# A change to a kernel

A Trainium2 kernel in raw Bass for eight cores. Each change is traced through the code before it is run; then its result is given, and at the end why.

## The inputs

From the reference program:

~~~python
D_MODEL = 1024
BATCH = 1
SEQ = 2048
DEPTH = 1
CHUNK = 64
N_MIXERS = 4
EXPAND = 2
D_INNER = EXPAND * D_MODEL
EPS = 1e-6
CONV_K = 31
FOX_HEAD_DIM = 128
FOX_HEADS = D_INNER // FOX_HEAD_DIM
QUERY_BLOCK = 128
GLA_HEADS = 4
GLA_KEY_DIM = D_INNER // 2
GLA_DK = GLA_KEY_DIM // GLA_HEADS
GLA_DV = D_INNER // GLA_HEADS
GLA_GATE_RANK = 16
GLA_GATE_NORM = 16.0
LRU_CONV_K = 4
LRU_BLOCKS = 16
LRU_BLOCK_W = D_INNER // LRU_BLOCKS
LRU_C = 8.0
kernel_name = "hybrid_interleaved_conv_fox_gla_rglru"
_drawn_inputs = setup_inputs
def setup_inputs(seed: int = 0) -> dict:
    key = jax.random.key(seed)
    ks = iter(jax.random.split(key, 40))
    f32 = jnp.float32
    def nrm(shape, scale):
        return jax.random.normal(next(ks), shape, f32) * scale
    def gain(shape):
        return 1.0 + nrm(shape, 0.01)
    n0, n1, n2, n3 = _count(0), _count(1), _count(2), _count(3)
    E, D = D_INNER, D_MODEL
    a0 = jax.random.uniform(next(ks), (n3, E), f32, 0.9, 0.999)
    s = a0 ** (1.0 / LRU_C)
    lam = jnp.log(s) - jnp.log1p(-s)
    return {
        "x": nrm((BATCH, SEQ, D), 1.0),
        "norm_g": gain((DEPTH, D)),
        "final_g": gain((D,)),
        "conv_w_in": nrm((n0, D, 3 * E), D ** -0.5),
        "conv_w_dw": nrm((n0, CONV_K, E), CONV_K ** -0.5),
        "conv_b_dw": nrm((n0, E), 0.02),
        "conv_ln_g": gain((n0, E)),
        "conv_ln_b": nrm((n0, E), 0.02),
        "conv_w_out": nrm((n0, E, D), E ** -0.5),
        "fox_w_in": nrm((n1, D, 4 * E + FOX_HEADS), D ** -0.5),
        "fox_b_f": 2.0 + nrm((n1, FOX_HEADS), 0.5),
        "fox_w_out": nrm((n1, E, D), E ** -0.5),
        "gla_w_in": nrm((n2, D, 2 * GLA_KEY_DIM + 2 * E), D ** -0.5),
        "gla_w_g1": nrm((n2, D, GLA_GATE_RANK), D ** -0.5),
        "gla_w_g2": nrm((n2, GLA_GATE_RANK, GLA_KEY_DIM), GLA_GATE_RANK ** -0.5),
        "gla_b_g": nrm((n2, GLA_KEY_DIM), 0.02),
        "gla_gn_g": gain((n2, GLA_DV)),
        "gla_w_out": nrm((n2, E, D), E ** -0.5),
        "lru_w_in": nrm((n3, D, 2 * E), D ** -0.5),
        "lru_w_conv": nrm((n3, LRU_CONV_K, E), LRU_CONV_K ** -0.5),
        "lru_b_conv": nrm((n3, E), 0.02),
        "lru_w_a": nrm((n3, LRU_BLOCKS, LRU_BLOCK_W, LRU_BLOCK_W), LRU_BLOCK_W ** -0.5),
        "lru_b_a": nrm((n3, E), 0.02),
        "lru_w_x": nrm((n3, LRU_BLOCKS, LRU_BLOCK_W, LRU_BLOCK_W), LRU_BLOCK_W ** -0.5),
        "lru_b_x": nrm((n3, E), 0.02),
        "lru_lam": lam,
        "lru_w_out": nrm((n3, E, D), E ** -0.5),
    }
def setup_inputs(seed=0):
    import zlib
    import numpy as np
    out = dict(_drawn_inputs(seed))
    spreads = {}
    factors = {'norm_g': 24.663,
     'final_g': 200.0,
     'conv_b_dw': 46.43,
     'conv_ln_g': 200.0,
     'conv_ln_b': 129.333}
    for name, (base, spread) in spreads.items():
        noise = np.random.default_rng([zlib.crc32(name.encode()), seed]).standard_normal(out[name].shape)
        drawn = base * np.exp(spread * noise) if base else spread * noise
        out[name] = __import__('jax').numpy.asarray(drawn.astype(out[name].dtype))
    for name, factor in factors.items():
        out[name] = (out[name] * factor).astype(out[name].dtype)
    return out
~~~

## The kernel

This version passes the check below. Parts that the changes do not touch are left out, as marked.

~~~python
from contextlib import ExitStack
import concourse.bass as bass
from concourse import mybir
CORES = 8
P = 128
SEQ = 2048
D = 1024
E = 2048
TAPS = 31
EPS = 1e-6
BLOCKS = E // P
PAIRS = BLOCKS // 2
KD = D // P
TOK = SEQ // CORES
TILES = TOK // P
PAD = 32
T = PAD + TOK
FIRST = PAD - (TAPS - 1)
X_PIECES = 4
KX = KD // X_PIECES
XC = 96
X_COLS = T // XC
BANK = 512
PART_A, PART_B, PART_G = 0, 1, 2
GATES_AFTER_PAIR = (0, 1, 1, 1, 1, 1, 1, 1)
ACT_TAPS = (14,) * 8
DVE_TAPS = tuple(TAPS - taps for taps in ACT_TAPS)
ADDS = tuple(taps // 2 for taps in ACT_TAPS)
ACT_STEP, DVE_STEP = 3.7, 3.7
LOOK = 6
HEAD_SPLITS = 3
RAW, SPLIT, PROD, PACC, SQ, UBANKS = 10, 5, 3, 6, 3, 4
BY_BLOCK = (0,)
LO_BY_DMA_FROM = 2
SPLIT_B = (3, 5, 7, 9, 11, 13, 15)
LATE = 3
RSTD_AT = 1, 1
OUT_FIRST = 3
SHIFT_PAIRS = 1
CENTER_PAIRS = 2
MERGE_AT = 8
TOTAL_PAIRS = 7
TOTALS_AT = (12, 16, 20)
SQUARES_AT = (1, 3, 5)
Y_GROUPS = [(0, 1), (1, 2)] + [(c, c + 2) for c in range(2, BLOCKS, 2)]
LAST_K = 4
Y_LO_1 = 10
WARM = 9, 5, 5, 4, 1
X_BC_K = 4
def chunk_order():
    order, gates = [(PART_G, 0)], iter(range(1, BLOCKS))
    for p in range(PAIRS):
        for blk in (2 * p, 2 * p + 1):
            order += [(PART_B, blk), (PART_A, blk)]
        order += [(PART_G, next(gates)) for _ in range(GATES_AFTER_PAIR[p])]
    return order + [(PART_G, blk) for blk in gates]
ORDER = chunk_order()
N_IN = len(ORDER)
N_ALL = N_IN + BLOCKS
AT = {chunk: i for i, chunk in enumerate(ORDER)}
def is_full(i):
    if i >= N_IN:
        return False
    kind, blk = ORDER[i]
    return kind == PART_G or kind == PART_B and blk not in SPLIT_B
FULL = [is_full(i) for i in range(N_ALL)]
RAW_GATES = 1 + sum(GATES_AFTER_PAIR[:PAIRS - 1])
def nth_split(i):
    return i - sum(FULL[:i])
SPLIT_CHUNKS = [i for i in range(N_ALL) if not FULL[i]]
def lo_on_dve(i):
    return i >= N_IN or ORDER[i][0] == PART_B or ORDER[i][1] < LO_BY_DMA_FROM
def nth_lo(i):
    return sum(lo_on_dve(j) == lo_on_dve(i) for j in SPLIT_CHUNKS if j < i)
def lo_slot_use(i):
    n = nth_split(i)
    return sum(not lo_on_dve(j) and (nth_split(j) - n) % SPLIT == 0 for j in SPLIT_CHUNKS if j < i) + 1
LAST_SPLIT_IN = max(i for i in SPLIT_CHUNKS if i < N_IN)
def out_after_y(g):
    return [k for k in (2 * g, 2 * g + 1) if OUT_FIRST <= k < BLOCKS]
TAP, MERGE, CENTER, TOTAL_C, TOTAL_S = "tap", "merge", "center", "total_c", "total_s"
def totals_at(p, n):
    steps = []
    if p == CENTER_PAIRS + 1 and n in TOTALS_AT:
        steps.append((TOTAL_C, TOTALS_AT.index(n)))
    if p > CENTER_PAIRS + 1 and p - 1 < TOTAL_PAIRS and n == TOTALS_AT[0]:
        steps.append((TOTAL_C, p - 1))
    if p == CENTER_PAIRS + 2 and n in SQUARES_AT:
        steps.append((TOTAL_S, SQUARES_AT.index(n)))
    if p > CENTER_PAIRS + 2 and p - 2 < TOTAL_PAIRS and n == SQUARES_AT[0]:
        steps.append((TOTAL_S, p - 2))
    return [(what, q, 0, side) for what, q in steps for side in range(2)]
def couples_of(p):
    if p in BY_BLOCK:
        return [(j, s) for s in range(2) for j in range(ADDS[p])]
    return [(j, s) for j in range(ADDS[p]) for s in range(2)]
def adds_of(p):
    if p in BY_BLOCK:
        return [(j, s) for s in range(2) for j in range(1, ADDS[p] + 1)]
    return [(j, 1) for j in range(1, ADDS[p] + 1)]
def add_side(p, s):
    return s if p in BY_BLOCK else 1
COUPLES = [(p, j, s) for p in range(PAIRS) for j, s in couples_of(p)]
COUPLE_AT = {couple: n for n, couple in enumerate(COUPLES)}
ADD_ORDER = [(p, j, s) for p in range(PAIRS) for j, s in adds_of(p)]
ADD_AT = {add: n for n, add in enumerate(ADD_ORDER)}
FILLS = [(p, j, s) for p, j, s in ADD_ORDER if j < ADDS[p]]
FILL_AT = {fill: n for n, fill in enumerate(FILLS)}
def conv_order():
    order = []
    for p in range(PAIRS):
        for n in range(2 * DVE_TAPS[p]):
            order.append((TAP, p, n // 2, n % 2))
            order += totals_at(p, n)
            if p and n == MERGE_AT:
                order += [(MERGE, p - 1, 0, side) for side in range(2)]
            if p == CENTER_PAIRS and n > MERGE_AT and (n - MERGE_AT) % 3 == 0 and (n - MERGE_AT) // 3 <= CENTER_PAIRS:
                order.append((CENTER, (n - MERGE_AT) // 3 - 1, 0, 0))
    return order + [(TOTAL_S, q, 0, side) for q in range(PAIRS - 2, TOTAL_PAIRS) for side in range(2)]
CONV = conv_order()
LAST_MERGES = [(MERGE, PAIRS - 1, 0, side) for side in range(2)]
TAPS_AND_MERGES = len(CONV)
CONV += LAST_MERGES
CONV_AT = {step: n for n, step in enumerate(CONV)}
def paced(count, budget, ready, fixed, cost):
    done, until, left = 0, [], 0.0
    for step in range(N_IN):
        left = min(left, 0.0) + budget - fixed(step)
        while done < count and left > 0 and ready(done) <= step:
            done, left = done + 1, left - cost
        until.append(done)
    return until
def split_next(step):
    return not FULL[step + LOOK] and lo_on_dve(step + LOOK)
def act_ready(n):
    p, _, s = COUPLES[n // 2]
    return AT[PART_A, 2 * p + add_side(p, s)] + (1 if p in (0, PAIRS - 1) else 2)
ACT_UNTIL = paced(2 * len(COUPLES), ACT_STEP, act_ready,
                  lambda i: 0.95 * (not FULL[i + LOOK]) * (1 if lo_on_dve(i + LOOK) else 2) + 0.28 * (ORDER[i][0] != PART_A), 0.41)
def adds_ready(products):
    done = 0
    while done < len(ADD_ORDER):
        p, j, side = ADD_ORDER[done]
        if 2 * COUPLE_AT[p, min(j, ADDS[p] - 1), side] + 2 > products:
            break
        done += 1
    return done
def dve_ready(n):
    what, p, _, _ = CONV[n]
    if what == MERGE:
        return next((i + 2 for i in range(N_IN) if ACT_UNTIL[i] >= 2 * COUPLE_AT[p, ADDS[p] - 1, 1] + 2), N_IN)
    return AT[PART_A, 2 * p + 1] + 1
DVE_UNTIL = paced(TAPS_AND_MERGES, DVE_STEP, dve_ready,
                  lambda i: 1.14 * split_next(i) + 0.37 * (ORDER[i][0] == PART_A), 0.40)
def step_of(n):
    return next((i for i in range(N_IN) if DVE_UNTIL[i] > n), N_IN)
def centered_at(p):
    return CONV_AT[(CENTER, p, 0, 0) if p < CENTER_PAIRS else (MERGE, p, 0, 1)]
SHIFT_STEP = step_of(CONV_AT[MERGE, SHIFT_PAIRS - 1, 0, 1]) + 1
SQUARE_STEP = [max(step_of(centered_at(p)) + 1, step_of(centered_at(0)) + 1 + p) for p in range(PAIRS)]
assert all(FULL[N_IN - LATE:N_IN]) and all(N_IN + k in SPLIT_CHUNKS for k in range(BLOCKS))
assert SHIFT_STEP + 2 <= step_of(CONV_AT[TAP, CENTER_PAIRS, 0, 0]) < N_IN
def conv_block_kernel(nc, xT, x_rows, ident_in, vec_in, w_dw, final_g, w_in, w_out, out):
    f32, f32r = mybir.dt.float32, mybir.dt.float32r
    ALU, ACT = mybir.AluOpType, mybir.ActivationFunctionType
    ctx = ExitStack()
    with ctx:
        base = 16512
        used = [base]
        def place(name, cols, dtype, at=None):
            if at is None:
                at = used[0]
                used[0] = at + 4 * cols
            return nc.alloc_sbuf_tensor_at(name, [P, cols], dtype, offset=at)
# ... lines 175 to 179 left out
        w_raw = place("w_raw", RAW * D, f32)
        w_hi = place("w_hi", SPLIT * D, f32r)
        w_lo = place("w_lo", SPLIT * D, f32r)
# ... lines 183 to 209 left out
        y_lo_2 = place("y_lo_2", (BLOCKS - Y_LO_1) * TOK, f32r, act_at)
        assert BLOCKS + Y_LO_1 <= 3 * KD * T // TOK and (BLOCKS - Y_LO_1) * TOK <= KD * T
        rows = place("rows", TILES * D, f32, v_at)
        fin_g = place("fin_g", D, f32, v_at + 4 * TILES * D)
        sq = place("sq", SQ * 2 * TOK, f32)
        var_bc = place("var_bc", TOK, f32)
        assert used[0] <= 229344, used[0]
# ... lines 217 to 220 left out
        u = [ctx.enter_context(nc.psum_tensor(f"u{n}", [P, BANK], f32)) for n in range(UBANKS)]
        acc = [ctx.enter_context(nc.psum_tensor(f"acc{n}", [P, BANK], f32)) for n in range(2)]
        bc_ps = ctx.enter_context(nc.psum_tensor("bc_ps", [P, BANK], f32))
        col_ps = ctx.enter_context(nc.psum_tensor("col_ps", [P, BANK], f32))
        shift, mean_bc, sq_bc = col_ps[:, 0:TOK], bc_ps[:, 0:TOK], bc_ps[:, TOK:2 * TOK]
        def part(t, n, size):
            return t[:, n * size:(n + 1) * size]
        def hk(t, k, lo=FIRST):
            return t[:, k * T + lo:(k + 1) * T]
        def stationary(t, i, k):
            at = (nth_split(i) % SPLIT) * D + k * P
            return t[:, at:at + P]
        def tap(c, k):
            return v[:, c * T + FIRST + k:c * T + FIRST + k + TOK]
        def weight(c, k):
            return wdw[:, c * TAPS + k:c * TAPS + k + 1]
        def blocks_in(t, g):
            lo, hi = Y_GROUPS[g]
            return t[:, lo * TOK:hi * TOK]
        def y_lo(lo, hi):
            if hi <= Y_LO_1:
                return y_lo_1[:, lo * TOK:hi * TOK]
            return y_lo_2[:, (lo - Y_LO_1) * TOK:(hi - Y_LO_1) * TOK]
        def blocks_of(t):
            return t.rearrange("p (c t) -> p c t", t=TOK)
        def over(ps, n):
            return ps.unsqueeze(1).broadcast_to([P, n, TOK])
        def sem(name):
            return ctx.enter_context(nc.semaphore(name))
        vec_in_sem, ident_loaded, wdw_in, fin_in = sem("vec_in"), sem("ident_in"), sem("wdw_in"), sem("fin_in")
        x_in = [sem(f"x_in{n}") for n in range(X_PIECES)]
        w_in_sem = [sem(f"w_in{n}") for n in range(RAW)]
        rows_in, rows_out = [sem(f"rows_in{n}") for n in range(TILES)], sem("rows_out")
        const_set, x_squared, x_added, x_folded = sem("const_set"), sem("x_squared"), sem("x_added"), sem("x_folded")
        x_col = sem("x_col")
        x_eps_set, x_rstd, x_diag, x_bc = sem("x_eps_set"), sem("x_rstd"), sem("x_diag"), sem("x_bc")
        x_gained, h_set, h_hi_set, h_lo_set = sem("x_gained"), sem("h_set"), sem("h_hi_set"), sem("h_lo_set")
        hi_set, neg_set, lo_set, mm_done = sem("hi_set"), sem("neg_set"), sem("lo_set"), sem("mm_done")
        lo_added = [sem(f"lo_added{n}") for n in range(SPLIT)]
        sig_ready, v_ready, gate_ready, raw_silu = sem("sig_ready"), sem("v_ready"), sem("gate_ready"), sem("raw_silu")
        first_gate = sem("first_gate")
        prod_ready, pool_added, tap_done = sem("prod_ready"), sem("pool_added"), sem("tap_done")
        conv_done, shift_bc, shift_set, centered = sem("conv_done"), sem("shift_bc"), sem("shift_set"), sem("centered")
        squared, sums_done, mean_sq = sem("squared"), sem("sums_done"), sem("mean_sq")
        total_c_set, total_s_set = sem("total_c_set"), sem("total_s_set")
        var_set, var_col = sem("var_set"), sem("var_col")
        v_eps_set, v_rstd, v_diag, v_bc = sem("v_eps_set"), sem("v_rstd"), sem("v_diag"), sem("v_bc")
        mean_off, scaled, swished, gated = sem("mean_off"), sem("scaled"), sem("swished"), sem("gated")
        y_hi_set, y_lo_set, out_done = sem("y_hi_set"), sem("y_lo_set"), sem("out_done")
        fin_scaled, summed, row_sq = sem("fin_scaled"), sem("summed"), sem("row_sq")
        row_eps_set, row_rstd, row_done = sem("row_eps_set"), sem("row_rstd"), sem("row_done")
        def wait_loaded(eng, i):
            eng.wait_ge(w_in_sem[i % RAW], 16 * (i // RAW + 1))
        def wait_lo(eng, i):
            if lo_on_dve(i):
                eng.wait_ge(lo_set, nth_lo(i) + 1)
            else:
                eng.wait_ge(lo_added[nth_split(i) % SPLIT], 16 * lo_slot_use(i))
        def wait_used(eng, i):
            eng.wait_ge(mm_done, i + 1)
        def wait_drained(eng, i):
            kind, blk = ORDER[i]
            eng.wait_ge({PART_A: v_ready, PART_B: sig_ready, PART_G: gate_ready}[kind], blk + 1)
        def free_split_slot(eng, i):
            n = nth_split(i)
            if n >= SPLIT:
                wait_used(eng, SPLIT_CHUNKS[n - SPLIT])
        def adds_through(p, j, side):
            return ADD_AT[p, j, side] + 1
        def taps_through(p, j, side):
            return 2 * sum(DVE_TAPS[:p]) + 2 * j + side + 1
        def wait_centered(eng, p):
            if p < CENTER_PAIRS:
                eng.wait_ge(centered, p + 1)
            else:
                eng.wait_ge(conv_done, 2 * p + 2)
        def source(i):
            if i < N_IN:
                kind, blk = ORDER[i]
                return w_in[kind * BLOCKS + blk]
            return w_out[i - N_IN]
        def wait_raw_free(eng, i):
            if FULL[i]:
                wait_used(eng, i)
            elif lo_on_dve(i):
                eng.wait_ge(lo_set, nth_lo(i) + 1)
            else:
                eng.wait_ge(neg_set, nth_lo(i) + 1)
        block = ctx.enter_context(nc.Block())
        @block.sync
        def _(sp):
            def load_w(i):
                if i >= RAW:
                    wait_raw_free(sp, i - RAW)
                sp.dma_start(part(w_raw, i % RAW, D), source(i)).then_inc(w_in_sem[i % RAW], 16)
            sp.dma_start(vec[:, :], vec_in).then_inc(vec_in_sem, 16)
            for n in range(X_PIECES):
                sp.dma_start(part(x_sb, n, KX * T), xT[n]).then_inc(x_in[n], 16)
            load_w(0)
            sp.dma_start(ident[:, :], ident_in).then_inc(ident_loaded, 16)
            load_w(1)
            sp.dma_start(wdw[:, :], w_dw).then_inc(wdw_in, 16)
            for i in range(2, N_ALL - LAST_K):
                load_w(i)
            sp.wait_ge(conv_done, BLOCKS)
            sp.dma_start(fin_g[:, :], final_g.partition_broadcast(P)).then_inc(fin_in, 16)
            for t in range(TILES):
                sp.dma_start(part(rows, t, D), x_rows[t * P:(t + 1) * P, :]).then_inc(rows_in[t], 16)
            for i in range(N_ALL - LAST_K, N_ALL):
                load_w(i)
            for t in range(TILES):
                for b in range(2):
                    sp.wait_ge(row_done, 2 * t + b + 1)
                    sp.dma_start(out[t * P:(t + 1) * P, b * BANK:(b + 1) * BANK],
                                 part(rows, 2 * t + b, BANK)).then_inc(rows_out, 16)
            sp.wait_ge(rows_out, 2 * TILES * 16)
        @block.scalar
        def _(act):
            def make_hi(i):
                if FULL[i]:
                    return
                wait_loaded(act, i)
                free_split_slot(act, i)
                nc.scalar.activation(part(w_hi, nth_split(i) % SPLIT, D), part(w_raw, i % RAW, D), ACT.Copy)\
                  .then_inc(hi_set, 1)
                if not lo_on_dve(i):
                    nc.scalar.activation(part(w_lo, nth_split(i) % SPLIT, D), part(w_raw, i % RAW, D), ACT.Copy,
                                         scale=-1.0).then_inc(neg_set, 1)
            def drain(i):
                kind, blk = ORDER[i]
                if kind == PART_A:
                    return
                act.wait_ge(mm_done, i + 1)
                if kind == PART_B:
                    if blk >= 2:
                        act.wait_ge(v_ready, blk - 1)
                    nc.scalar.activation(part(sig, blk % 2, T)[:, FIRST:T], u[i % UBANKS][:, FIRST:T], ACT.Sigmoid)\
                      .then_inc(sig_ready, 1)
                else:
                    nc.scalar.activation(part(gate, blk, TOK), u[i % UBANKS][:, 0:TOK],
                                         ACT.Copy if blk < RAW_GATES else ACT.Silu).then_inc(gate_ready, 1)
            def products(lo, hi):
                for r in range(lo, hi):
# ... lines 364 to 366 left out
                    if k == 0:
                        act.wait_ge(v_ready, c + 1)
                        if c >= PACC:
                            act.wait_ge(conv_done, c - PACC + 1)
                    if j == 0:
                        dst = part(pacc, c % PACC, 2 * TOK)
                    else:
                        fill = FILL_AT[p, j, add_side(p, s)]
                        if side == 0 and fill >= PROD and (p in BY_BLOCK or s == 0):
                            act.wait_ge(pool_added, adds_through(*FILLS[fill - PROD]))
                        dst = part(prod, 2 * (fill % PROD) + s, 2 * TOK)
                    dst = dst[:, side * TOK:(side + 1) * TOK]
# ... lines 379 to 381 left out
                    else:
                        nc.scalar.activation(dst, tap(c, k), ACT.Copy, scale=weight(c, k)).then_inc(prod_ready, 1)
            def square(p):
                wait_centered(act, p)
                if p >= SQ:
                    act.wait_ge(total_s_set, 2 * (p - SQ + 1))
                nc.scalar.activation(part(sq, p % SQ, 2 * TOK), part(conv, p, 2 * TOK), ACT.Square).then_inc(squared, 1)
            for n in range(X_PIECES):
                act.wait_ge(x_in[n], 16)
                nc.scalar.activation(part(x_sq, n, KX * T), part(x_sb, n, KX * T), ACT.Square).then_inc(x_squared, 1)
            for i in range(HEAD_SPLITS):
                make_hi(i)
            for n in range(X_PIECES):
                act.wait_ge(h_set, n + 1)
                nc.scalar.activation(part(h_hi, n, KX * T), part(h, n, KX * T), ACT.Copy).then_inc(h_hi_set, 1)
            for i in range(HEAD_SPLITS, LOOK):
                make_hi(i)
            act.wait_ge(wdw_in, 16)
            for i in range(N_IN - LATE):
                if i:
# ... lines 402 to 405 left out
                if i == SHIFT_STEP + 1:
                    act.wait_ge(shift_bc, 1)
                    nc.scalar.activation(shift, bc_ps[:, 0:TOK], ACT.Copy).then_inc(shift_set, 1)
                for p in range(PAIRS):
                    if SQUARE_STEP[p] == i:
# ... lines 411 to 416 left out
            make_hi(N_IN + 1)
            act.wait_ge(sums_done, 1)
            nc.scalar.activation(msq[:, :], bc_ps[:, 0:TOK], ACT.Square).then_inc(mean_sq, 1)
            act.wait_ge(gate_ready, RAW_GATES)
            act.wait_ge(first_gate, 1)
            nc.scalar.activation(gate[:, 0:RAW_GATES * TOK], gate[:, 0:RAW_GATES * TOK], ACT.Silu).then_inc(raw_silu, 1)
            act.wait_ge(var_col, TILES)
            act.wait_ge(v_rstd, 1)
            for t in range(TILES):
                nc.scalar.activation(diag[:, t * P:(t + 1) * P], ident[:, :], ACT.Copy, scale=v_r[:, t:t + 1])\
# ... lines 427 to 429 left out
            def swish(g):
                act.wait_ge(scaled, g + 1)
                for c in range(*Y_GROUPS[g]):
                    nc.scalar.activation(part(conv, c, TOK), part(conv, c, TOK), ACT.Silu,
                                         scale=lng[:, c:c + 1], bias=lnb[:, c:c + 1]).then_inc(swished, 1)
            def split_y(g):
                act.wait_ge(gated, g + 1)
                if g == 0:
                    wait_used(act, LAST_SPLIT_IN)
                nc.scalar.activation(blocks_in(y_hi, g), blocks_in(conv, g), ACT.Copy).then_inc(y_hi_set, 1)
            swish(0)
            for g in range(len(Y_GROUPS)):
# ... lines 442 to 448 left out
            for t in range(TILES):
                for b in range(2):
                    act.wait_ge(summed, 2 * t + b + 1)
                    nc.scalar.activation(u[2 * t + b][:, :], part(rows, 2 * t + b, BANK), ACT.Square,
                                         accum_out=row_ss[:, 2 * t + b:2 * t + b + 1]).then_inc(row_sq, 1)
        @block.vector
        def _(dve):
            def make_lo(i):
                if FULL[i] or not lo_on_dve(i):
                    return
                dve.wait_ge(hi_set, nth_split(i) + 1)
                slot = nth_split(i) % SPLIT
                nc.vector.tensor_tensor(part(w_lo, slot, D), part(w_raw, i % RAW, D),
                                        part(w_hi, slot, D).bitcast(f32), ALU.subtract).then_inc(lo_set, 1)
            def glu(i):
                kind, blk = ORDER[i]
                if kind != PART_A:
                    return
                dve.wait_ge(mm_done, i + 1)
                dve.wait_ge(sig_ready, blk + 1)
                nc.vector.tensor_tensor(part(v, blk, T)[:, FIRST:T], u[i % UBANKS][:, FIRST:T],
                                        part(sig, blk % 2, T)[:, FIRST:T], ALU.mult).then_inc(v_ready, 1)
            def conv_steps(lo, hi):
                for what, p, j, side in CONV[lo:hi]:
                    c = 2 * p + side
                    if what == TAP:
                        conv_tap(p, j, side, c)
                    elif what == MERGE:
                        dve.wait_ge(pool_added, adds_through(p, ADDS[p], add_side(p, side)))
                        dve.wait_ge(tap_done, taps_through(p, DVE_TAPS[p] - 1, side))
                        nc.vector.tensor_tensor(part(conv, c, TOK), dve_sum(p, side),
                                                part(pacc, c % PACC, 2 * TOK)[:, 0:TOK], ALU.add).then_inc(conv_done, 1)
                    elif what == TOTAL_C:
                        wait_centered(dve, p)
                        add_total(mean_bc, all_c, part(conv, c, TOK), c, total_c_set)
                    elif what == TOTAL_S:
                        dve.wait_ge(squared, p + 1)
                        add_total(sq_bc, all_s, part(sq, 2 * (p % SQ) + side, TOK), c, total_s_set)
                    else:
                        dve.wait_ge(shift_set, 1)
                        dve.wait_ge(conv_done, 2 * p + 2)
                        piece = blocks_of(part(conv, p, 2 * TOK))
                        nc.vector.tensor_tensor(piece, piece, over(shift, 2), ALU.subtract).then_inc(centered, 1)
            def add_total(total, all_of, piece, c, done):
                if c == 0:
                    nc.vector.tensor_scalar(total, piece, 1.0, None, op0=ALU.mult).then_inc(done, 1)
                    return
                dve.wait_ge(done, c)
                nc.vector.tensor_tensor(total if c < 2 * TOTAL_PAIRS - 1 else all_of[:, :], total, piece, ALU.add)\
                  .then_inc(done, 1)
            def dve_sum(p, side):
                return part(acc[side], p % 2, TOK)
            def conv_tap(p, j, side, c):
# ... lines 502 to 510 left out
                elif j == 0:
                    dve.wait_ge(shift_set, 1)
                    nc.vector.scalar_tensor_tensor(out=a, in0=tap(c, k), scalar=weight(c, k), in1=shift,
                                                   op0=ALU.mult, op1=ALU.subtract).then_inc(tap_done, 1)
                else:
                    nc.vector.scalar_tensor_tensor(out=a, in0=tap(c, k),
# ... lines 517 to 550 left out
            for n in range(X_PIECES):
                dve.wait_ge(h_hi_set, n + 1)
                nc.vector.tensor_tensor(part(h_lo, n, KX * T), part(h, n, KX * T),
                                        part(h_hi, n, KX * T).bitcast(f32), ALU.subtract).then_inc(h_lo_set, 1)
            for i in range(HEAD_SPLITS, LOOK):
                make_lo(i)
# ... lines 557 to 571 left out
            dve.wait_ge(mean_sq, 1)
            nc.vector.tensor_tensor(var_bc[:, :], sq_bc, msq[:, :], ALU.subtract).then_inc(var_set, 1)
            dve.wait_ge(var_set, 1)
            for t in range(TILES):
# ... lines 576 to 578 left out
            dve.wait_ge(var_col, TILES)
            nc.vector.tensor_scalar(v_eps, v_var, EPS, None, op0=ALU.add).then_inc(v_eps_set, 1)
            def take_mean_off(g):
                piece, n = blocks_of(blocks_in(conv, g)), Y_GROUPS[g][1] - Y_GROUPS[g][0]
                nc.vector.tensor_tensor(piece, piece, over(bc_ps[:, 0:TOK], n), ALU.subtract).then_inc(mean_off, 1)
            def scale(g):
                piece, n = blocks_of(blocks_in(conv, g)), Y_GROUPS[g][1] - Y_GROUPS[g][0]
                dve.wait_ge(mean_off, g + 1)
                nc.vector.tensor_tensor(piece, piece, over(col_ps[:, 0:TOK], n), ALU.mult).then_inc(scaled, 1)
            def apply_gate(g):
                hi = Y_GROUPS[g][1]
                dve.wait_ge(swished, hi)
                dve.wait_ge(raw_silu, 1)
                dve.wait_ge(gate_ready, max(hi, RAW_GATES))
                nc.vector.tensor_tensor(blocks_in(conv, g), blocks_in(conv, g), blocks_in(gate, g), ALU.mult)\
                  .then_inc(gated, 1)
            def split_y(g):
                dve.wait_ge(y_hi_set, g + 1)
                lo, hi = Y_GROUPS[g]
                if lo >= Y_LO_1:
                    wait_used(dve, N_IN - 1)
                nc.vector.tensor_tensor(y_lo(lo, hi), blocks_in(conv, g), blocks_in(y_hi, g).bitcast(f32),
                                        ALU.subtract).then_inc(y_lo_set, 1)
            for g in range(4):
                take_mean_off(g)
# ... lines 604 to 618 left out
            for t in range(TILES):
                dve.wait_ge(rows_in[t], 16)
                for b in range(2):
                    dve.wait_ge(out_done, 2 * t + b + 1)
                    nc.vector.tensor_tensor(part(rows, 2 * t + b, BANK), u[2 * t + b][:, :], part(rows, 2 * t + b, BANK),
                                            ALU.add).then_inc(summed, 1)
                dve.wait_ge(row_sq, 2 * t + 2)
                nc.vector.tensor_scalar(row_eps[:, t:t + 1], row_ss[:, 2 * t:2 * t + 1], row_ss[:, 2 * t + 1:2 * t + 2],
                                        float(D) * EPS, op0=ALU.add, op1=ALU.add).then_inc(row_eps_set, 1)
                dve.wait_ge(row_rstd, t + 1)
                dve.wait_ge(fin_scaled, 1)
# ... lines 630 to 635 left out
        def _(pool):
            pool.wait_ge(vec_in_sem, 16)
            for k in range(KD):
                if k % KX == 0:
                    pool.wait_ge(x_in[k // KX], 16)
                nc.gpsimd.tensor_scalar(part(xg, k, T), part(x_sb, k, T), nrm[:, k:k + 1], 1.0,
                                        op0=ALU.mult, op1=ALU.mult).then_inc(x_gained, 1)
            pool.wait_ge(const_set, 1)
            pool.wait_ge(x_eps_set, 1)
            nc.gpsimd.tensor_tensor(x_r, x_eps, half4[0:XC, 0:X_COLS], ALU.pow).then_inc(x_rstd, 1)
            def add_lo(i):
                if FULL[i] or lo_on_dve(i):
                    return
                pool.wait_ge(neg_set, nth_lo(i) + 1)
                slot = nth_split(i) % SPLIT
                pool.dma_start(part(w_lo, slot, D), source(i), accum_op=ALU.add).then_inc(lo_added[slot], 16)
            def add_products(lo, hi):
                for n in range(lo, hi):
                    p, j, side = ADD_ORDER[n]
                    first = side if p in BY_BLOCK else 0
                    at = ((2 * p + first) % PACC) * 2 * TOK
                    total = pacc[:, at:at + (side - first + 1) * 2 * TOK]
                    if j < ADDS[p]:
                        pool.wait_ge(prod_ready, 2 * COUPLE_AT[p, j, side] + 2)
                        if j > 1:
                            pool.wait_ge(pool_added, adds_through(p, j - 1, side))
                        at = (2 * (FILL_AT[p, j, side] % PROD) + first) * 2 * TOK
                        nc.gpsimd.tensor_tensor(total, total, prod[:, at:at + (side - first + 1) * 2 * TOK], ALU.add)\
                          .then_inc(pool_added, 1)
                    else:
                        pool.wait_ge(pool_added, adds_through(p, ADDS[p] - 1, side))
                        halves = total.rearrange("p (s h t) -> p s h t", h=2, t=TOK)
                        nc.gpsimd.tensor_tensor(halves[:, :, 0, :], halves[:, :, 0, :], halves[:, :, 1, :], ALU.add)\
                          .then_inc(pool_added, 1)
            for i in range(N_IN):
                if i + LOOK < N_IN:
                    add_lo(i + LOOK)
                add_products(adds_ready(ACT_UNTIL[i - 1]) if i else 0, adds_ready(ACT_UNTIL[i]))
            add_products(adds_ready(ACT_UNTIL[N_IN - 1]), len(ADD_ORDER))
            pool.wait_ge(v_eps_set, 1)
            nc.gpsimd.tensor_tensor(v_r, v_eps, half4[:, 0:TILES], ALU.pow).then_inc(v_rstd, 1)
            for t in range(TILES):
                pool.wait_ge(row_eps_set, t + 1)
                nc.gpsimd.tensor_tensor(row_r[:, t:t + 1], row_eps[:, t:t + 1], half4[:, 0:1], ALU.pow).then_inc(row_rstd, 1)
        @block.tensor
        def _(pe):
            pe.wait_ge(const_set, 4)
            def warm_up():
                for n in range(X_PIECES + 1):
                    if n:
                        pe.wait_ge(x_in[n - 1], 16)
                    for _ in range(WARM[n]):
                        nc.tensor.matmul(u[UBANKS - 1][:, 0:P], ones_e[:, :], ones_e[:, :], start=True, stop=True)
            warm_up()
            for half in range(2):
                pe.wait_ge(x_folded, half + 1)
                for n in range(X_COLS):
                    at = half * T + n * XC
                    last = nc.tensor.matmul(col_ps[0:XC, n:n + 1], x_sum[:, at:at + XC], ones[:, 0:1],
                                            start=half == 0 and n == 0, stop=half == 1, skip_group_check=True)
            last.then_inc(x_col, 1)
            def spread_x_rstd():
                pe.wait_ge(x_diag, X_COLS)
                for n in range(X_COLS):
                    last = nc.tensor.matmul(bc_ps[:, n * XC:(n + 1) * XC], ones[0:XC, :], diag[0:XC, n * XC:(n + 1) * XC],
                                            start=True, stop=True)
                last.then_inc(x_bc, 1)
            def spread_rstd():
                pe.wait_ge(v_diag, TILES)
                for t in range(TILES):
                    last = nc.tensor.matmul(col_ps[:, t * P:(t + 1) * P], ones[:, :], diag[:, t * P:(t + 1) * P],
                                            start=True, stop=True)
                last.then_inc(v_bc, 1)
            def project(i):
                lo = PAD if ORDER[i][0] == PART_G else FIRST
                to = u[i % UBANKS][:, 0:TOK] if lo == PAD else u[i % UBANKS][:, FIRST:T]
                if i >= UBANKS:
                    wait_drained(pe, i - UBANKS)
                if FULL[i]:
                    wait_loaded(pe, i)
                    for k in range(KD):
                        if i == 0:
                            if k == X_BC_K:
                                spread_x_rstd()
                            pe.wait_ge(x_gained, k + 1)
                        if i == 1 and k % KX == 0:
                            pe.wait_ge(h_set, k // KX + 1)
                        if (i - (N_IN - LATE), k) == RSTD_AT:
                            spread_rstd()
                        at = (i % RAW) * D + k * P
                        last = nc.tensor.matmul(to, w_raw[:, at:at + P], hk(h if i else xg, k, lo),
                                                start=k == 0, stop=k == KD - 1)
                else:
                    wait_lo(pe, i)
                    for k in range(KD):
                        if i == SPLIT_CHUNKS[0] and k % KX == 0:
                            pe.wait_ge(h_lo_set, k // KX + 1)
                        for n, (w, hp) in enumerate(((w_hi, h_hi), (w_hi, h_lo), (w_lo, h_hi))):
                            last = nc.tensor.matmul(to, stationary(w, i, k), hk(hp, k, lo),
                                                    start=k == 0 and n == 0, stop=k == KD - 1 and n == 2)
                last.then_inc(mm_done, 1)
            def sum_for_shift():
                for c in range(2 * SHIFT_PAIRS):
                    pe.wait_ge(conv_done, c + 1)
                    last = nc.tensor.matmul(bc_ps[:, 0:TOK], ones_s[:, :], part(conv, c, TOK),
                                            start=c == 0, stop=c == 2 * SHIFT_PAIRS - 1)
                last.then_inc(shift_bc, 1)
            def add_totals():
                pe.wait_ge(total_c_set, 2 * TOTAL_PAIRS)
                pe.wait_ge(total_s_set, 2 * TOTAL_PAIRS)
                nc.tensor.matmul(mean_bc, ones_e[:, :], all_c[:, :], start=True, stop=False, skip_group_check=True)
                nc.tensor.matmul(sq_bc, ones_e[:, :], all_s[:, :], start=False, stop=False, skip_group_check=True)
            def add_sums(p):
                wait_centered(pe, p)
                for side in range(2):
                    nc.tensor.matmul(mean_bc, ones_e[:, :], part(conv, 2 * p + side, TOK), start=False,
                                     stop=p == PAIRS - 1 and side == 1, skip_group_check=True)
                pe.wait_ge(squared, p + 1)
                for side in range(2):
                    last = nc.tensor.matmul(sq_bc, ones_e[:, :], part(sq, 2 * (p % SQ) + side, TOK), start=False,
                                            stop=p == PAIRS - 1 and side == 1, skip_group_check=True)
                if p == PAIRS - 1:
                    last.then_inc(sums_done, 1)
# ... lines 759 to 767 left out
            def wait_y(k):
                pe.wait_ge(y_lo_set, next(g for g, (lo, hi) in enumerate(Y_GROUPS) if k < hi) + 1)
            def out_step(k, t, b, last_k):
                i = N_IN + k
                y_parts = part(y_hi, k, TOK), y_lo(k, k + 1)
                for n, (y, w) in enumerate(((0, w_hi), (1, w_hi), (0, w_lo))):
                    at = (nth_split(i) % SPLIT) * D + b * BANK
                    last = nc.tensor.matmul(u[2 * t + b][:, :], y_parts[y][:, t * P:(t + 1) * P],
                                            w[:, at:at + BANK], start=k == 0 and n == 0, stop=last_k and n == 2)
                return last
            for k in range(BLOCKS - LAST_K):
                wait_lo(pe, N_IN + k)
                wait_y(k)
                for t in range(TILES):
                    for b in range(2):
                        if k == 0:
                            wait_drained(pe, N_IN - UBANKS + 2 * t + b)
                        last = out_step(k, t, b, False)
                last.then_inc(mm_done, 1)
# ... lines 787 to 794 left out
def kernel(**inputs):
# ... lines 796 to 799 left out
    def arr(name):
        return np.asarray(inputs[name])
    def by_partition(a):
        return np.ascontiguousarray(a.reshape(-1, P).T)
# ... lines 804 to 827 left out
    args = [nc.dram_tensor(f"{n}_dram", in_maps[0][n].shape, mb.dt.from_np(in_maps[0][n].dtype),
                           kind="ExternalInput").ap() for n in names]
    out = nc.dram_tensor("out_dram", (TOK, D), mb.dt.float32, kind="ExternalOutput").ap()
# ... lines 831 to 834 left out
~~~

## The check

Each version is built for the chip and then run in the instruction-level simulator with its race detector on. The run must end, and the outputs must be finite and agree with the reference within bounds. A version can fail by a data race, a semaphore race, a deadlock, NaN or inf, wrong values, a read of memory that it has not written, or a refusal by the build. The simulator fills memory that was never written with NaN and refuses most reads of bytes that still belong to an earlier tile.

## Change 1, to the kernel above

~~~diff
--- before.py
+++ after.py
@@ -29,10 +29,11 @@
 ACT_STEP, DVE_STEP = 3.7, 3.7
 LOOK = 6
 HEAD_SPLITS = 3
-RAW, SPLIT, PROD, PACC, SQ, UBANKS = 10, 5, 3, 6, 3, 4
+RAW, SPLIT, PROD, PACC, SQ, UBANKS = 6, 7, 3, 6, 3, 4
 BY_BLOCK = (0,)
-LO_BY_DMA_FROM = 2
-SPLIT_B = (3, 5, 7, 9, 11, 13, 15)
+FULL_W, LO_BY_DVE, LO_BY_NEG, HI_BY_CAST = "full", "lo_by_dve", "lo_by_neg", "hi_by_cast"
+LOOK_CAST = 8
+DMA_SEMS = 8
 LATE = 3
 RSTD_AT = 1, 1
 OUT_FIRST = 3
@@ -58,23 +59,38 @@
 N_IN = len(ORDER)
 N_ALL = N_IN + BLOCKS
 AT = {chunk: i for i, chunk in enumerate(ORDER)}
-def is_full(i):
+def way_of(i):
     if i >= N_IN:
-        return False
+        return LO_BY_DVE
     kind, blk = ORDER[i]
-    return kind == PART_G or kind == PART_B and blk not in SPLIT_B
-FULL = [is_full(i) for i in range(N_ALL)]
+    if kind == PART_G:
+        return FULL_W
+    if kind == PART_A:
+        return LO_BY_DVE if blk < 2 else HI_BY_CAST
+    if blk < 2:
+        return FULL_W
+    return LO_BY_DVE if blk % 2 else LO_BY_NEG
+WAY = [way_of(i) for i in range(N_ALL)]
+FULL = [way == FULL_W for way in WAY]
 RAW_GATES = 1 + sum(GATES_AFTER_PAIR[:PAIRS - 1])
+def nth(ways, i):
+    return sum(way in ways for way in WAY[:i])
 def nth_split(i):
-    return i - sum(FULL[:i])
+    return nth((LO_BY_DVE, LO_BY_NEG, HI_BY_CAST), i)
+def nth_raw(i):
+    return nth((FULL_W, LO_BY_DVE, LO_BY_NEG), i)
+def nth_hi(i):
+    return nth((LO_BY_DVE, LO_BY_NEG), i)
+def nth_dve_lo(i):
+    return nth((LO_BY_DVE,), i)
+def nth_neg(i):
+    return nth((LO_BY_NEG, HI_BY_CAST), i)
+def nth_cast(i):
+    return nth((HI_BY_CAST,), i)
 SPLIT_CHUNKS = [i for i in range(N_ALL) if not FULL[i]]
+RAW_CHUNKS = [i for i in range(N_ALL) if WAY[i] != HI_BY_CAST]
 def lo_on_dve(i):
-    return i >= N_IN or ORDER[i][0] == PART_B or ORDER[i][1] < LO_BY_DMA_FROM
-def nth_lo(i):
-    return sum(lo_on_dve(j) == lo_on_dve(i) for j in SPLIT_CHUNKS if j < i)
-def lo_slot_use(i):
-    n = nth_split(i)
-    return sum(not lo_on_dve(j) and (nth_split(j) - n) % SPLIT == 0 for j in SPLIT_CHUNKS if j < i) + 1
+    return WAY[i] == LO_BY_DVE
 LAST_SPLIT_IN = max(i for i in SPLIT_CHUNKS if i < N_IN)
 def out_after_y(g):
     return [k for k in (2 * g, 2 * g + 1) if OUT_FIRST <= k < BLOCKS]
@@ -136,7 +152,7 @@
     p, _, s = COUPLES[n // 2]
     return AT[PART_A, 2 * p + add_side(p, s)] + (1 if p in (0, PAIRS - 1) else 2)
 ACT_UNTIL = paced(2 * len(COUPLES), ACT_STEP, act_ready,
-                  lambda i: 0.95 * (not FULL[i + LOOK]) * (1 if lo_on_dve(i + LOOK) else 2) + 0.28 * (ORDER[i][0] != PART_A), 0.41)
+                  lambda i: 0.95 * {FULL_W: 0, LO_BY_NEG: 2}.get(WAY[i + LOOK], 1) + 0.28 * (ORDER[i][0] != PART_A), 0.41)
 def adds_ready(products):
     done = 0
     while done < len(ADD_ORDER):
@@ -230,6 +246,10 @@
         def stationary(t, i, k):
             at = (nth_split(i) % SPLIT) * D + k * P
             return t[:, at:at + P]
+        def split_slot(t, i):
+            return part(t, nth_split(i) % SPLIT, D)
+        def raw_slot(i):
+            return part(w_raw, nth_raw(i) % RAW, D)
         def tap(c, k):
             return v[:, c * T + FIRST + k:c * T + FIRST + k + TOK]
         def weight(c, k):
@@ -256,7 +276,8 @@
         x_eps_set, x_rstd, x_diag, x_bc = sem("x_eps_set"), sem("x_rstd"), sem("x_diag"), sem("x_bc")
         x_gained, h_set, h_hi_set, h_lo_set = sem("x_gained"), sem("h_set"), sem("h_hi_set"), sem("h_lo_set")
         hi_set, neg_set, lo_set, mm_done = sem("hi_set"), sem("neg_set"), sem("lo_set"), sem("mm_done")
-        lo_added = [sem(f"lo_added{n}") for n in range(SPLIT)]
+        lo_added = [sem(f"lo_added{n}") for n in range(DMA_SEMS)]
+        hi_cast = [sem(f"hi_cast{n}") for n in range(DMA_SEMS)]
         sig_ready, v_ready, gate_ready, raw_silu = sem("sig_ready"), sem("v_ready"), sem("gate_ready"), sem("raw_silu")
         first_gate = sem("first_gate")
         prod_ready, pool_added, tap_done = sem("prod_ready"), sem("pool_added"), sem("tap_done")
@@ -270,12 +291,13 @@
         fin_scaled, summed, row_sq = sem("fin_scaled"), sem("summed"), sem("row_sq")
         row_eps_set, row_rstd, row_done = sem("row_eps_set"), sem("row_rstd"), sem("row_done")
         def wait_loaded(eng, i):
-            eng.wait_ge(w_in_sem[i % RAW], 16 * (i // RAW + 1))
+            n = nth_raw(i)
+            eng.wait_ge(w_in_sem[n % RAW], 16 * (n // RAW + 1))
         def wait_lo(eng, i):
             if lo_on_dve(i):
-                eng.wait_ge(lo_set, nth_lo(i) + 1)
+                eng.wait_ge(lo_set, nth_dve_lo(i) + 1)
             else:
-                eng.wait_ge(lo_added[nth_split(i) % SPLIT], 16 * lo_slot_use(i))
+                eng.wait_ge(lo_added[nth_neg(i) % DMA_SEMS], 16 * (nth_neg(i) // DMA_SEMS + 1))
         def wait_used(eng, i):
             eng.wait_ge(mm_done, i + 1)
         def wait_drained(eng, i):
@@ -300,19 +322,22 @@
                 return w_in[kind * BLOCKS + blk]
             return w_out[i - N_IN]
         def wait_raw_free(eng, i):
-            if FULL[i]:
+            if WAY[i] == FULL_W:
                 wait_used(eng, i)
-            elif lo_on_dve(i):
-                eng.wait_ge(lo_set, nth_lo(i) + 1)
+            elif WAY[i] == LO_BY_DVE:
+                eng.wait_ge(lo_set, nth_dve_lo(i) + 1)
             else:
-                eng.wait_ge(neg_set, nth_lo(i) + 1)
+                eng.wait_ge(neg_set, nth_neg(i) + 1)
         block = ctx.enter_context(nc.Block())
         @block.sync
         def _(sp):
             def load_w(i):
-                if i >= RAW:
-                    wait_raw_free(sp, i - RAW)
-                sp.dma_start(part(w_raw, i % RAW, D), source(i)).then_inc(w_in_sem[i % RAW], 16)
+                if WAY[i] == HI_BY_CAST:
+                    return
+                n = nth_raw(i)
+                if n >= RAW:
+                    wait_raw_free(sp, RAW_CHUNKS[n - RAW])
+                sp.dma_start(raw_slot(i), source(i)).then_inc(w_in_sem[n % RAW], 16)
             sp.dma_start(vec[:, :], vec_in).then_inc(vec_in_sem, 16)
             for n in range(X_PIECES):
                 sp.dma_start(part(x_sb, n, KX * T), xT[n]).then_inc(x_in[n], 16)
@@ -339,13 +364,16 @@
             def make_hi(i):
                 if FULL[i]:
                     return
+                if WAY[i] == HI_BY_CAST:
+                    act.wait_ge(hi_cast[nth_cast(i) % DMA_SEMS], 16 * (nth_cast(i) // DMA_SEMS + 1))
+                    nc.scalar.activation(split_slot(w_lo, i), split_slot(w_hi, i).bitcast(f32), ACT.Copy, scale=-1.0)\
+                      .then_inc(neg_set, 1)
+                    return
                 wait_loaded(act, i)
                 free_split_slot(act, i)
-                nc.scalar.activation(part(w_hi, nth_split(i) % SPLIT, D), part(w_raw, i % RAW, D), ACT.Copy)\
-                  .then_inc(hi_set, 1)
-                if not lo_on_dve(i):
-                    nc.scalar.activation(part(w_lo, nth_split(i) % SPLIT, D), part(w_raw, i % RAW, D), ACT.Copy,
-                                         scale=-1.0).then_inc(neg_set, 1)
+                nc.scalar.activation(split_slot(w_hi, i), raw_slot(i), ACT.Copy).then_inc(hi_set, 1)
+                if WAY[i] == LO_BY_NEG:
+                    nc.scalar.activation(split_slot(w_lo, i), raw_slot(i), ACT.Copy, scale=-1.0).then_inc(neg_set, 1)
             def drain(i):
                 kind, blk = ORDER[i]
                 if kind == PART_A:
@@ -456,10 +484,9 @@
             def make_lo(i):
                 if FULL[i] or not lo_on_dve(i):
                     return
-                dve.wait_ge(hi_set, nth_split(i) + 1)
-                slot = nth_split(i) % SPLIT
-                nc.vector.tensor_tensor(part(w_lo, slot, D), part(w_raw, i % RAW, D),
-                                        part(w_hi, slot, D).bitcast(f32), ALU.subtract).then_inc(lo_set, 1)
+                dve.wait_ge(hi_set, nth_hi(i) + 1)
+                nc.vector.tensor_tensor(split_slot(w_lo, i), raw_slot(i), split_slot(w_hi, i).bitcast(f32),
+                                        ALU.subtract).then_inc(lo_set, 1)
             def glu(i):
                 kind, blk = ORDER[i]
                 if kind != PART_A:
@@ -643,12 +670,17 @@
             pool.wait_ge(const_set, 1)
             pool.wait_ge(x_eps_set, 1)
             nc.gpsimd.tensor_tensor(x_r, x_eps, half4[0:XC, 0:X_COLS], ALU.pow).then_inc(x_rstd, 1)
+            def cast_hi(i):
+                if WAY[i] != HI_BY_CAST:
+                    return
+                free_split_slot(pool, i)
+                pool.dma_start(split_slot(w_hi, i), source(i)).then_inc(hi_cast[nth_cast(i) % DMA_SEMS], 16)
             def add_lo(i):
                 if FULL[i] or lo_on_dve(i):
                     return
-                pool.wait_ge(neg_set, nth_lo(i) + 1)
-                slot = nth_split(i) % SPLIT
-                pool.dma_start(part(w_lo, slot, D), source(i), accum_op=ALU.add).then_inc(lo_added[slot], 16)
+                pool.wait_ge(neg_set, nth_neg(i) + 1)
+                pool.dma_start(split_slot(w_lo, i), source(i), accum_op=ALU.add)\
+                    .then_inc(lo_added[nth_neg(i) % DMA_SEMS], 16)
             def add_products(lo, hi):
                 for n in range(lo, hi):
                     p, j, side = ADD_ORDER[n]
@@ -667,7 +699,11 @@
                         halves = total.rearrange("p (s h t) -> p s h t", h=2, t=TOK)
                         nc.gpsimd.tensor_tensor(halves[:, :, 0, :], halves[:, :, 0, :], halves[:, :, 1, :], ALU.add)\
                           .then_inc(pool_added, 1)
+            for i in range(LOOK_CAST):
+                cast_hi(i)
             for i in range(N_IN):
+                if i + LOOK_CAST < N_IN:
+                    cast_hi(i + LOOK_CAST)
                 if i + LOOK < N_IN:
                     add_lo(i + LOOK)
                 add_products(adds_ready(ACT_UNTIL[i - 1]) if i else 0, adds_ready(ACT_UNTIL[i]))
@@ -722,7 +758,7 @@
                             pe.wait_ge(h_set, k // KX + 1)
                         if (i - (N_IN - LATE), k) == RSTD_AT:
                             spread_rstd()
-                        at = (i % RAW) * D + k * P
+                        at = (nth_raw(i) % RAW) * D + k * P
                         last = nc.tensor.matmul(to, w_raw[:, at:at + P], hk(h if i else xg, k, lo),
                                                 start=k == 0, stop=k == KD - 1)
                 else:
~~~

### Trace

1. Hunks in order.
- Constants: `RAW` 10→6, `SPLIT` 5→7; `LOOK_CAST = 8` and `DMA_SEMS = 8` are new.
- `way_of` gives each chunk one of four ways; the counters `nth_raw`, `nth_hi`, `nth_dve_lo`, `nth_neg`, `nth_cast` index slots and semaphores.
- `ACT_UNTIL`: the fixed cost per step changes, so pacing changes.
- `split_slot`, `raw_slot`: views of `w_hi`/`w_lo` and `w_raw`.
- Semaphores: eight `lo_added`, eight `hi_cast`.
- `wait_loaded`, `wait_lo`, `wait_raw_free`, `load_w`: re-indexed; cast chunks are not loaded into `w_raw`.
- `make_hi`, `make_lo`: a cast branch negates `w_hi` into `w_lo`.
- Pool: `cast_hi` added, `add_lo` re-indexed, a prologue over `range(LOOK_CAST)`, one call per trip.
- `project`: `w_raw` offset from `nth_raw`.

2. Space. A slot is 1024 fp32 columns, 4096 bytes. `w_raw` falls by 4×4096 = 16384 bytes; `w_hi` and `w_lo` each grow by 2×4096, together 16384. The total is unchanged, so `assert used[0] <= 229344` sees the same number.

3. `ORDER`, by hand. Index 0 is G0. Pair 0 gives B0, A0, B1, A1 at 1 to 4, and `GATES_AFTER_PAIR[0]` is 0. Pair 1 gives B2 5, A2 6, B3 7, A3 8, G1 9. Pair 2 gives B4 10, A4 11, B5 12, A5 13, G2 14. Pair 7 ends at 39, then G8 to G15 fill 40 to 47, so `N_IN` = 48.
Ways: 0, 1, 3 full; 2, 4 by DVE; 5 (B2, even, not below 2) `LO_BY_NEG`; 6, 8 cast; 7 DVE; 9 full; 10 neg; 11, 13 cast; 12 DVE. Both assertions on `FULL` and `SPLIT_CHUNKS` hold: 45 to 47 are gates and the output chunks are split.

4. Raw ring. `nth_raw` runs 0 to 5 for chunks 0 to 5, then 7→6, 9→7, 10→8, 12→9. Load 7 waits for chunk 0 through `mm_done >= 1`; load 10 for chunk 2 through `lo_set >= 1`; load 15 (raw 11) for chunk 5 through `neg_set >= 1`. Could a reload overtake a reader? Full chunks free on matmul completion, DVE ones on the subtraction, neg ones on the second of two ScalarE reads, and the Trainium skill's PSUM page gives ScalarE a strict FIFO queue. The semaphore `w_in_sem[n % RAW]` cannot collect two loads at once, since load n+6 follows the consumption of load n. At the tail, load 59 now waits for the low part of chunk 53 instead of 49; whether a left-out wait on `fin_in` precedes that is not visible.

5. Cast legality. `pool.dma_start(split_slot(w_hi, i), source(i))` writes fp32 into an f32r tile. The Trainium skill's DMA page ties cast to SWDGE, issued from GpSimd, and says a float32r destination always casts. The queue is Pool, so the operand is permitted.

6. Who writes `w_hi` and `w_lo` for a cast chunk? The Pool DMA writes `w_hi`; ACT waits for the full 16 on `hi_cast`, writes −hi to `w_lo` and raises `neg_set`; Pool waits for `neg_set` and adds the source; PE waits on `lo_added`. Each link is a semaphore carrying full completion. Slot reuse by Pool is held by `free_split_slot(pool, i)`. This chain is sound where every member is issued.

7. Rotating DMA semaphores. Can entry n+8 of `lo_added` fill the count PE awaits for entry n? Entry n+8 is at least eight split chunks later, and its slot waits on the split chunk seven back, which is after entry n's chunk; that needs `mm_done` past entry n. Ordered where entry n is actually issued.

8. Is every member issued? The first nine neg entries are chunks 5, 6, 8, 10, 11, 13, 15, 16, 18, numbered 0 to 8. Callers of `add_lo`: only the Pool loop, `if i + LOOK < N_IN: add_lo(i + LOOK)`, starting at i = 0. Its first argument is therefore 6. The new prologue, `for i in range(LOOK_CAST): cast_hi(i)`, calls `cast_hi` alone. Nothing calls `add_lo(5)`. In the earlier code the first DMA-made low part was A2 at 6, and B2 was full, so starting at 6 missed nothing. The printed Pool body is whole from `def _(pool)` on.

9. What does PE do at chunk 5? `FULL[5]` is false, so `project(5)` runs `wait_lo(pe, 5)`: `lo_on_dve(5)` is false, `nth_neg(5)` is 0, so it waits for `lo_added[0] >= 16`. ACT has done its part: `make_hi(5)` in `range(HEAD_SPLITS, LOOK)` writes both halves and raises `neg_set` to 1. `add_lo(6)` waits for `neg_set >= 2` and increments `lo_added[1]`, not `[0]`.

10. Could a later DMA satisfy `lo_added[0]`? The next user is entry 8, chunk 18, issued at Pool trip i = 12. Before that, split indices are 2→0, 4→1, 5→2, 6→3, 7→4, 8→5, 10→6, 11→7, 12→8, 13→9. Prologue casts 6 have n = 3 and need no wait; trip 0 casts 8. Trip 3 casts 11: n = 7 waits on chunk 2, `mm_done >= 3`, which PE reaches. Trip 5 casts 13: n = 9 waits on `SPLIT_CHUNKS[2]` = 5, `mm_done >= 6`. PE has completed only chunks 0 to 4, so `mm_done` stays at 5. If Pool reaches trip 5 it stops there; any earlier stop on products keeps it from trip 12 as well.

11. Does anything else raise `lo_added[0]`? The semaphore is raised in `add_lo` only. So PE waits on an increment that sits behind Pool's wait on PE. No matmul reads the unfinished low part, since PE stops before its first matmul of chunk 5; hence no wrong value is formed first.

12. Weighing. The missing `add_lo(5)` is certain on every schedule and is met at chunk 5 of the input projection. The `fin_in` question of step 4 lies far later and remains only possible. Forecast: PE halts for ever on `lo_added[0] >= 16`, Pool halts on `mm_done >= 6` at the latest, the other engines follow, and the run ends as a deadlock.

Verdict before the run: it deadlocks (chance of passing: 3 in 100).

### Result

The version deadlocked.

~~~text
DeadlockException: Deadlock detected!
simulate(): machine quiescent with 46 timeline(s) still parked — deadlock:
  core 0 I-114: parked on SemWait { wait: SyncWait { sync_type: semaphore, id: 133, ant_name: Some("mm_done"), wait_mode: sem_ge_imm, wait_value: Some(10), wait_reg: None }, receive_overhead_ns: 0 }
  core 0 I-1812: parked on SemWait { wait: SyncWait { sync_type: semaphore, id: 133, ant_name: Some("mm_done"), wait_mode: sem_ge_imm, wait_value: Some(6), wait_reg: None }, receive_overhead_ns: 8 }
  core 0 I-2169: parked on SemWait { wait: SyncWait { sync_type: semaphore, id: 134, ant_name: Some("lo_added0"), wait_mode: sem_ge_imm, wait_value: Some(16), wait_reg: None }, receive_overhead_ns: 29 }
~~~

## Trying a fix

Steps 8 to 11 found it. I-2169 is PE in `project(5)`, waiting for `lo_added0` at 16 without its `add_lo(5)`. I-1812, `mm_done` 6, fits Pool's `cast_hi(13)`; I-114, `mm_done` 10, fits the load of chunk 19. Three of 46 parked timelines are printed.

~~~diff
--- before.py
+++ after.py
@@ -702,4 +702,6 @@
             for i in range(LOOK_CAST):
                 cast_hi(i)
+            for i in range(LOOK):
+                add_lo(i)
             for i in range(N_IN):
                 if i + LOOK_CAST < N_IN:
~~~

Below `LOOK`, only chunk 5 needs an added low part, so the prologue issues exactly `add_lo(5)`. Its wait for `neg_set` at 1 is met by `make_hi(5)`, which needs no later Pool work. PE then completes chunk 5 and releases `cast_hi(13)`. No space or semaphore is added. The remaining risk is hidden: load 59 now waits for the low part of chunk 53 before `fin_g` is loaded, and the left-out lines may order those two the other way. Chance of passing: 77 in 100.

The patched version passed the check.

The pass confirms that the low part of chunk 5 was the only block on completion, and that load 59 waiting for chunk 53 does no harm in the simulator; the patched version was not run on a chip. The patch cures the fault and keeps the change whole. Its one added wait is Pool's for `neg_set >= 1`, before trip 0. Starting the trips at -1 instead would also call `add_lo(5)`, but `ACT_UNTIL[i]` and `ACT_UNTIL[i - 1]` would then read from the end of the list.

## Why change 1 failed

The rule comes from the code: a count is never reached when its first increment is not issued, and its next one lies behind a wait for progress by the engine that awaits that count. Before the change B2 was full, and the first DMA-made low half was A2 at 6, just where the Pool loop begins. A chip would hang at the same wait; a chip was not run.

The trace in hindsight. Step 8 decided it, by setting the loop's first argument, 6, against neg chunk 5; steps 9 to 11 followed it to two of the three waits that the message prints.

The result agrees with Pool having got as far as the wait for 6, which step 10 left conditional ("If Pool reaches trip 5"), but the message names no engine, and ACT's `drain(5)` also waits for `mm_done >= 6`. The `fin_in` doubt of step 4 rests on left-out lines; the patched version shares that load order and passed, so the doubt did not show as a fault in the simulator.

To carry over. When a change gives an early chunk a new way of being prepared, check that each look-ahead loop's first index, together with its prologue, reaches that chunk on every engine that takes part.
